# A change to a kernel

A Trainium2 kernel in Tile. Each change is traced through the code before it is run; then its result is given, and at the end why.

## The inputs

From the reference program:

~~~python
D_MODEL = 2048
BATCH = 1
SEQ = 256
DEPTH = 1
HEAD_DIM = 128
ROPE_THETA = 10000.0
Q_BLOCK = 128
NEG_INF = -1e30
FOX_HEADS = 6
NSA_HEADS = 4
CMP_LEN = 32
CMP_STRIDE = 16
CMP_HIDDEN = 256
SLC_LEN = 64
SLC_TOPN = 16
WIN = 512
SLC_FORCE = 1e4
DSA_HEADS = 6
DSA_KV_RANK = 256
IDX_HEADS = 16
IDX_DIM = 64
IDX_TOPK_MAX = 256
D_FF = ((8 * D_MODEL + 3 * 256 - 1) // (3 * 256)) * 256
PLE_DIM = 256
ALPHA = (2 * DEPTH) ** 0.25
BETA = (8 * DEPTH) ** -0.25
IN_COLS = sum(w for _, w in SPLITS)
kernel_name = 'hybrid_fox_nsa_dsa_deepnorm'
_drawn_inputs = setup_inputs
def setup_inputs(seed: int = 0) -> dict:
    key = jax.random.key(seed)
    ks = jax.random.split(key, 24)
    L, D = DEPTH, D_MODEL
    cw = CMP_LEN * HEAD_DIM
    def nrm(k, shape, s):
        return jax.random.normal(k, shape, jnp.float32) * s
    return {
        'x': nrm(ks[0], (BATCH, SEQ, D), 1.0),
        'p': nrm(ks[1], (DEPTH, BATCH, SEQ, PLE_DIM), 1.0),
        'w_in': nrm(ks[2], (L, D, IN_COLS), D ** -0.5),
        'fox_f_bias': 3.0 + nrm(ks[3], (L, FOX_HEADS), 0.5),
        'nsa_pe_k': nrm(ks[4], (L, CMP_LEN, HEAD_DIM), 0.1),
        'nsa_pe_v': nrm(ks[5], (L, CMP_LEN, HEAD_DIM), 0.1),
        'nsa_cmp_k1': nrm(ks[6], (L, cw, CMP_HIDDEN), cw ** -0.5),
        'nsa_cmp_k2': nrm(ks[7], (L, CMP_HIDDEN, HEAD_DIM), CMP_HIDDEN ** -0.5),
        'nsa_cmp_v1': nrm(ks[8], (L, cw, CMP_HIDDEN), cw ** -0.5),
        'nsa_cmp_v2': nrm(ks[9], (L, CMP_HIDDEN, HEAD_DIM), CMP_HIDDEN ** -0.5),
        'dsa_kv_norm': 1.0 + nrm(ks[10], (L, DSA_KV_RANK), 0.02),
        'dsa_kv_up': nrm(ks[11], (L, DSA_KV_RANK, 2 * HEAD_DIM), DSA_KV_RANK ** -0.5),
        'w_br_fox': nrm(ks[12], (L, FOX_HEADS * HEAD_DIM, D), (FOX_HEADS * HEAD_DIM) ** -0.5),
        'w_br_nsa': nrm(ks[13], (L, NSA_HEADS * HEAD_DIM, D), (NSA_HEADS * HEAD_DIM) ** -0.5),
        'w_br_dsa': nrm(ks[14], (L, DSA_HEADS * HEAD_DIM, D), (DSA_HEADS * HEAD_DIM) ** -0.5),
        'w_out': nrm(ks[15], (L, D, D), BETA * D ** -0.5),
        'ln1_g': 1.0 + nrm(ks[16], (L, D), 0.02),
        'ln1_b': nrm(ks[17], (L, D), 0.02),
        'w_ffn_in': nrm(ks[18], (L, D, 2 * D_FF), BETA * D ** -0.5),
        'w_ffn_out': nrm(ks[19], (L, D_FF, D), BETA * D_FF ** -0.5),
        'ln2_g': 1.0 + nrm(ks[20], (L, D), 0.02),
        'ln2_b': nrm(ks[21], (L, D), 0.02),
        'w_ple_in': nrm(ks[22], (L, PLE_DIM, D), BETA * PLE_DIM ** -0.5),
        'w_ple_gate': nrm(ks[23], (L, D, D), D ** -0.5),
    }
def setup_inputs(seed=0):
    import zlib
    import numpy as np
    out = dict(_drawn_inputs(seed))
    spreads = {}
    factors = {'nsa_pe_k': 8.0,
     'nsa_pe_v': 7.818,
     'nsa_cmp_k1': 3.347,
     'nsa_cmp_k2': 3.238,
     'dsa_kv_norm': 8.0,
     'ln1_g': 8.341,
     'ln1_b': 8.123,
     'ln2_g': 8.657,
     'ln2_b': 8.327,
     'fox_f_bias': 3.867}
    for name, (base, spread) in spreads.items():
        noise = np.random.default_rng([zlib.crc32(name.encode()), seed]).standard_normal(out[name].shape)
        drawn = base * np.exp(spread * noise) if base else spread * noise
        out[name] = jnp.asarray(drawn.astype(out[name].dtype))
    for name, factor in factors.items():
        out[name] = (out[name] * factor).astype(out[name].dtype)
    return out
~~~

## The kernel

This version passes the check below. Parts that the changes do not touch are left out, as marked.

~~~python
import math
from contextlib import ExitStack, nullcontext
import numpy as np
import concourse.bass as bass
import concourse.tile as tile
from concourse import mybir
from concourse._compat import with_exitstack
F32 = mybir.dt.float32
F32R = mybir.dt.float32r
AF = mybir.ActivationFunctionType
ALU = mybir.AluOpType
P = 128
S = 256
DM = 2048
KT = DM // P
DFF = 5632
HD = 128
SCALE = HD ** -0.5
ALPHA = 2.0 ** 0.25
NEG = -1e30
BIG = 3e38
WIDTH, TICKS, YS, YC = 3, 3, 2, 3
LONG1, LONG2, LONG3 = 8, 4, 5
WARM = 9
BEFORE = 4
SEVEN_GATES = (1, 2, 4, 5, 6)
SEVEN, SEVEN_MORE, SEVEN_MIX, SEVEN_OUT = (2, 4, 6), (2, 4, 5, 6), (2, 4, 6), (2, 4, 7, 9, 12, 14, 16)
STAY, AHEAD = 1, 1
SEVEN_MOST = (2, 3, 4, 5, 6)
PREPARED, PREPARE_FROM = (tuple((c, 2) for c in range(2, 8)), ((1, 2), (8, 2), (9, 2), (10, 2))), 12
NCMP = 15
PSUM = bass.MemoryType.PSUM
_W = [
    ("fox_q", 768), ("fox_k", 768), ("fox_v", 768), ("fox_f", 6),
    ("nsa_q", 512), ("nsa_kc", 128), ("nsa_vc", 128), ("nsa_ks", 128), ("nsa_vs", 128),
    ("nsa_kw", 128), ("nsa_vw", 128), ("nsa_g", 12),
    ("dsa_q", 768), ("dsa_ckv", 256), ("idx_q", 1024), ("idx_k", 64), ("idx_w", 16),
    ("gate", 6144),
]
_OFF, _o = {}, 0
for _n, _w in _W:
    _OFF[_n] = (_o, _w)
    _o += _w
def _cols(name, a=0, b=None):
    o, w = _OFF[name]
    return (o + a, o + (w if b is None else b))
CHUNKS = {
# ... lines 48 to 57 left out
CONST = {}
def _const_array():
    parts, at = [], 0
    def add(name, a):
        nonlocal at
        full = np.zeros((P, a.shape[1]), np.float32)
        full[: a.shape[0]] = a
        CONST[name] = (at, a.shape[1])
        at += a.shape[1]
        parts.append(full)
    i = np.arange(P)
    causal = np.where(i[None, :] <= i[:, None], 0.0, NEG).astype(np.float32)
    def tables(dim):
        inv = np.float32(1.0) / (np.float32(10000.0) ** (np.arange(0, dim, 2, dtype=np.float32) / np.float32(dim)))
        ang = np.arange(S, dtype=np.float32)[:, None] * inv[None, :].astype(np.float32)
        return np.cos(ang).astype(np.float32), np.sin(ang).astype(np.float32)
# ... lines 74 to 79 left out
    add("tri", (i[:, None] <= i[None, :]).astype(np.float32))
    CONST["first"] = (0, at)
    for h in range(2):
        add(f"cos{h}", np.concatenate([c[h * P:(h + 1) * P]] * 2, 1))
        add(f"sin{h}", s[h * P:(h + 1) * P])
    CONST["second"] = (0, at)
    add("mask", np.concatenate([causal, np.zeros((P, P), np.float32), causal], 1))
    ends = np.arange(NCMP) * 16 + 31
# ... lines 88 to 96 left out
_CONSTS = _const_array()
@with_exitstack
def build(ctx: ExitStack, tc: tile.TileContext, A: dict):
    nc = tc.nc
    PE, DVE, ACT, POOL = nc.tensor, nc.vector, nc.scalar, nc.gpsimd
    keep = ctx.enter_context(tc.tile_pool(name="keep", bufs=1))
    wp = ctx.enter_context(tc.tile_pool(name="wp", bufs=4))
    k4 = ctx.enter_context(tc.tile_pool(name="k4", bufs=16))
    gp = ctx.enter_context(tc.tile_pool(name="gp", bufs=3))
    acc = ctx.enter_context(tc.tile_pool(name="acc", bufs=4, space=PSUM))
    scp = ctx.enter_context(tc.tile_pool(name="scp", bufs=4, space=PSUM))
    dram = ctx.enter_context(tc.tile_pool(name="dram", bufs=10, space=bass.MemoryType.DRAM))
    prepared = {}
    ident = keep.tile([P, P], F32, name="ident")
    def acc_tile():
        return acc.tile([P, 512], F32, name="acc")
    def sc_tile():
        return scp.tile([P, 512], F32, name="sc")
    split_last, loaded = [], [None, None]
    def halves(src, hi, lo):
        split_last[:] = [ACT.activation(hi, src, AF.Copy).ins, DVE.tensor_sub(lo, src, hi.bitcast(F32)).ins]
    def weight_group(src, nk, w, pool=None):
        raw = wp.tile([P, 1024], F32, name="raw", bufs=3)
        if pool is None:
            hi = wp.tile([P, 1024], F32R, name="whi")
            lo = wp.tile([P, 1024], F32R, name="wlo")
        elif callable(pool):
            hi, lo = pool()
        else:
            hi, lo = (pool.tile([P, 1024], F32R, name=f"w{x}4", tag="k4") for x in "hl")
# ... lines 127 to 130 left out
        return v(hi), v(lo)
    side, beside, now, newest = [], [], [0], [None]
    def add(gen, *after):
        task = {"gen": gen, "after": after, "done": False, "at": 0}
        side.append(task)
        return task
    def tick():
        now[0] += 1
        for t in [t for t in beside if t["at"] <= now[0]]:
            try:
                t["at"] = now[0] + (next(t["gen"]) or 1)
            except StopIteration:
                beside.remove(t)
        active = [t for t in side if all(u["done"] for u in t["after"])][:WIDTH]
        for t in [t for t in active if t["at"] <= now[0]][:TICKS]:
            try:
                t["at"] = now[0] + (next(t["gen"]) or 1)
            except StopIteration:
                t["done"] = True
                side.remove(t)
    def on_the_side(gen):
        add(gen)["at"] = now[0] + next(gen)
    first = [None, 0]
    def behind():
        first[1] -= 1
        return tc.issue_after(first[0]) if first[0] is not None and first[1] < 0 else nullcontext()
    def gemm(src, X, kt, w, sizes=(), spare=(), between=None, parts=1, rider=None, bank=None):
        ps = [(bank or acc_tile)() for _ in range(1 + parts)]
        cols = [[(ps[0][:, :w], slice(0, w))], []]
        for i in range(parts):
            cols[1].append((ps[1 + i][:, :w // parts], slice(i * w // parts, (i + 1) * w // parts)))
        nk = 1
        while nk * 2 * w <= 1024 and nk < 8:
            nk *= 2
        rest, at = list(sizes), 0
        while at < kt:
            W = []
            sizes = rest.pop(0) if rest else [nk]
            many = len(sizes) > 4
            for g, n in enumerate(sizes):
                n = min(n, kt - at)
                pool = spare[g] if many and g < len(spare) else None
                with behind():
                    hi, lo = weight_group(src[:, at:at + n, :], n, w, pool)
                W.append((at, n, hi, lo))
                at += n
            newest[0] = lo[:, 0, :]
            if rider and at == 3 * nk:
                with tc.issue_after(split_last[0]), tc.issue_after(split_last[1]):
                    rider()
            for half in range(2):
                if half and not rest and at == kt and between:
                    between(ps)
                c = slice(half * P, (half + 1) * P)
# ... lines 185 to 194 left out
    class Forms:
        def __init__(self, pool, other):
            self.t, self.later, self.pool, self.other = {}, {}, pool, other
        def put(self, p, X, pool=None, tag="k4"):
            t = (pool or self.pool).tile([P, 2, 4, P], F32R, name="xf", tag=tag)
# ... lines 200 to 202 left out
            s = self.other.tile([P, 8, P], F32, name="xs", tag="k4")
# ... lines 204 to 214 left out
        def __call__(self, p, j):
            return self.t[p][:, 0, j, :], self.t[p][:, 1, j, :]
    def pair_gemm(a, b, X, F, seven, kt, pool, banks, mid=None, out=None, slots=None, defer=False, long=0, spare=(),
                  between=None, riders={}, ahead=None, behind_=None, loads_behind=None, prepared={}):
        own, other = banks
        c = [[own() for _ in range(2)] for _ in range(2)]
        m = {}
        hs = [slice(0, P), slice(P, S)]
        np_, last = kt // 2, max(seven)
        def product(o, x, w, first=False, stop=False):
            (xh, xl), (h, l) = x, w
            PE.matmul(o, xh, h, start=first, stop=False)
            PE.matmul(o, xl, h, start=False, stop=False)
            PE.matmul(o, xh, l, start=False, stop=stop)
        def split(src, name, pool):
            n = src.shape[1]
            hi, lo = (pool.tile([P, 2, 512], F32R, name=f"w{name}{x}", tag="k4" if pool is slots else f"w{name}{x}")
                      for x in ("hi", "lo"))
            halves(src, hi[:, :n, :], lo[:, :n, :])
            return [(hi[:, i, :], lo[:, i, :]) for i in range(n)]
        def leave():
            t = [(out[j] if out else g_tile)() for j in range(2)]
            e = [[t[j][:, h, :] for j in range(2)] for h in range(2)]
            ACT.copy(e[0][0], m[1])
            DVE.tensor_add(e[0][1], e[0][0], m[6])
            DVE.tensor_add(e[1][0], e[0][1], m[7])
            DVE.tensor_add(e[1][1], e[1][0], m[5])
            DVE.tensor_add(e[0][1], e[0][1], m[5])
            return [[(mid or (lambda h, j, o: o))(h, j, e[h][j]) for j in range(2)] for h in range(2)]
        def load(p):
            if p == 0 and ahead:
                ra = rb = raw = None
            elif slots:
                rb, ra = (slots.tile([P, 2, 512], F32, name=f"raw{x}", tag="k4") for x in "ba")
                raw = None
            else:
                raw = pool.tile([P, 4, 512], F32, name="raw8", bufs=3)
                rb, ra = raw[:, 0:2, :], raw[:, 2:4, :]
            if p in prepared:
                nc.sync.dma_start(raw[:, 1:2, :], b[:, 2 * p + 1:2 * p + 2, :])
                loaded[0] = nc.sync.dma_start(ra, a[:, 2 * p:2 * p + 2, :]).ins
            elif rb is not None:
                with tc.issue_after(loads_behind) if loads_behind is not None else nullcontext():
                    nc.sync.dma_start(rb, b[:, 2 * p:2 * p + 2, :])
                    loaded[0] = nc.sync.dma_start(ra, a[:, 2 * p:2 * p + 2, :]).ins
            x = [[tuple(t[:, hs[h]] for t in X(2 * p + k)) for k in range(2)] for h in range(2)]
            for q in F.later.pop(p, [p + 1] if p + 1 in seven and p + 1 not in F.t else []):
                F.put(q, X)
            return ra, rb, raw, x
        def plain(p, h, x, w):
            for j in range(2):
                for k in range(2):
                    product(c[h][j], x[h][k], w[j][k], p == 0 and k == 0, p == np_ - 1 and k == 1)
        def finals(halves_=(0, 1)):
            for h in halves_:
                for j in range(2):
                    DVE.tensor_add(e[h][j], e[h][j], c[h][j])
            return e
        for p in range(np_ - long):
# ... lines 274 to 286 left out
            if p in prepared:
                t = [pool.tile([P, 2, 512], F32R, name=f"wt{x}") for x in ("hi", "lo", "hi", "lo")]
                for i in range(4):
                    nc.sync.dma_start(t[i].bitcast(F32), prepared[p][:, 2 * i:2 * i + 2, :])
                (t3, t1), (t2, t4) = [(t[0][:, i, :], t[1][:, i, :]) for i in range(2)], [(t[i][:, 0, :], t[i][:, 1, :]) for i in (2, 3)]
                b11, b21 = split(ra, "", wp)
                b22, = split(rb[:, 1:2, :], "", wp)
            else:
                with tc.issue_after(behind_) if behind_ is not None and not m else nullcontext():
                    t = [wp.tile([P, 1024], F32, name="raw", bufs=3).rearrange("p (k w) -> p k w", k=2) for _ in range(2)]
# ... lines 297 to 319 left out
        if long:
            W = []
            for i, p in enumerate(range(np_ - long, np_)):
                ra, rb, _, x = load(p)
                name, q = spare[i - 2] if i >= 2 else ("", wp)
                W.append((p, x, [split(ra, name, q), split(rb, name, q)]))
            for h in range(2):
                for p, x, w in W:
# ... lines 328 to 334 left out
    class Halves:
        raw = {}
        def __init__(self, *pools):
            self.t = []
            for pool in pools:
                self.add(pool)
        def add(self, pool):
            self.t.append(tuple(pool.tile([P, 4, S], F32R, name=f"k4{x}", tag="k4") for x in "hl"))
        def __call__(self, k):
            h, l = self.t[k // 4]
            return h[:, k % 4, :], l[:, k % 4, :]
        def put(self, k, n, half, src, hi_from=None):
            h, l = self.t[k // 4]
            c = slice(half * P, (half + 1) * P)
            halves(src, h[:, k % 4:k % 4 + n, c], l[:, k % 4:k % 4 + n, c])
    def to_dmajor(X, k0, src, half, raw=None, bank=None):
        tp = (bank or sc_tile)()
        for i in range(4):
            PE.transpose(tp[:, i * P:(i + 1) * P], src[:, i * P:(i + 1) * P], ident)
        tp = tp.rearrange("p (n t) -> p n t", n=4)
        if X is not None:
            X.put(k0, 4, half, tp)
        if raw is not None:
            raw(half, k0, tp)
    def g_tile():
        return gp.tile([P, 2, 512], F32, name="g", tag="g")
    def gates(n):
        G = {}
        for b, name in enumerate(("fox", "nsa")):
            ps = gemm(A["gate"][b * 4 + n], X, KT, 512)
            G[name] = g_tile()
            for h in range(2):
                ACT.activation(G[name][:, h, :], ps[h], AF.Sigmoid)
        return G
    with ExitStack() as at:
        ka = at.enter_context(tc.tile_pool(name="ka", bufs=7))
        cp = at.enter_context(tc.tile_pool(name="cp", bufs=1))
        tm = at.enter_context(tc.tile_pool(name="tm", bufs=2))
        sm = at.enter_context(tc.tile_pool(name="sm", bufs=4))
        ones = cp.tile([P, P], F32, name="ones")
# ... lines 375 to 378 left out
        X = Halves(*[k4] * 4)
        x_at = [0]
        def load_x(k):
            while x_at[0] <= k:
                k0 = x_at[0]
                n = 1 if k0 < 2 else 2
                raw = tm.tile([P, 2, S], F32, name="ra", bufs=4)
                nc.sync.dma_start(raw[:, :n], A["xT"][:, k0:k0 + n, :])
                h, l = X.t[k0 // 4]
                b = slice(k0 % 4, k0 % 4 + n)
                halves(raw[:, :n], h[:, b, :], l[:, b, :])
                x_at[0] = k0 + n
        def X_first(k):
            load_x(k)
            return X(k)
        cst = cp.tile([P, _CONSTS.shape[1]], F32, name="cst")
        C = {n: cst[:, a:a + w] for n, (a, w) in CONST.items()}
        gkv = cp.tile([P, 256], F32, name="gkv")
        fbias = cp.tile([P, 6], F32, name="fbias")
        peT = cp.tile([P, 2, 32], F32, name="peT")
        kvup = cp.tile([P, 2, 256], F32, name="kvup")
        cmp2 = cp.tile([P, 2, 2, P], F32, name="cmp2")
        half_c = cp.tile([P, 2], F32, name="half_c")
        n1, n2 = CONST["first"][1], CONST["second"][1]
        def load(tile, src, part=None):
            t = tile if part is None else tile[:, part]
            corner = t
            while len(corner.shape) > 2:
                corner = corner[:, 0]
            POOL.tensor_copy(corner[:1, :1], newest[0].bitcast(F32)[:1, :1])
            nc.sync.dma_start(t, src if part is None else src[:, part])
        def load_first():
            load(cst, A["consts"], slice(0, n1))
            load(gkv, A["dsa_kv_norm"].partition_broadcast(P))
            load(fbias, A["fox_f_bias"].partition_broadcast(P))
            DVE.tensor_copy(ident, C["ident"])
            POOL.memset(half_c, -0.5)
        def load_rest():
            load(kvup, A["kvup"])
            yield
            load(cst, A["consts"], slice(n1, n2))
            yield 3
            load(cst, A["consts"], slice(n2, cst.shape[1]))
            yield 3
            load(peT, A["peT"])
            load(cmp2, A["cmp2"])
        def bc_heads(t, nh):
            return t.unsqueeze(1).broadcast_to([t.shape[0], nh, t.shape[1]])
        def rope(src, nh, d, cos, sin, out):
            n = src.shape[0]
            h = d // 2
            tb = tm.tile([P, 512], F32, name="rb", bufs=1)
            s3 = src.rearrange("p (n d) -> p n d", n=nh)
            o3 = out.rearrange("p (n d) -> p n d", n=nh)
            b3 = tb[:n, :nh * d].rearrange("p (n d) -> p n d", n=nh)
            DVE.tensor_tensor(o3, s3, bc_heads(cos, nh), op=ALU.mult)
            DVE.tensor_tensor(b3[:, :, :h], s3[:, :, h:], bc_heads(sin, nh), op=ALU.mult)
            DVE.tensor_tensor(b3[:, :, h:], s3[:, :, :h], bc_heads(sin, nh), op=ALU.mult)
            DVE.tensor_sub(o3[:, :, :h], o3[:, :, :h], b3[:, :, :h])
            DVE.tensor_add(o3[:, :, h:], o3[:, :, h:], b3[:, :, h:])
        def transposed(src, dst, copy=None):
            n = src.shape[1] // P
            tp = sc_tile()
            for i in range(n):
                PE.transpose(tp[:, i * P:(i + 1) * P], src[:, i * P:(i + 1) * P], ident)
            (copy or ACT.copy)(dst, tp[:, :n * P].rearrange("p (n t) -> p n t", n=n))
        def softmax(qT, kT, mask, gate, out):
# ... lines 446 to 448 left out
            p = tm.tile([P, 384], F32, name="p", bufs=3)
            nm = sm.tile([P, 2], F32, name="nm")
            rs = sm.tile([P, 2], F32, name="rs")
            for h, c in enumerate((slice(0, P), slice(P, 384))):
                DVE.tensor_tensor_reduce(p[:, c], ps[:, c], mask[:, c], scale=-SCALE, scalar=BIG,
                                         op0=ALU.add, op1=ALU.min, accum_out=nm[:, h:h + 1])
                ACT.activation(p[:, c], p[:, c], AF.Exp, bias=nm[:, h:h + 1], scale=-1.0,
                               accum_out=rs[:, h:h + 1])
            rr = sm.tile([P, 2], F32, name="rr")
            DVE.reciprocal(rr, rs)
            if gate is not None:
                DVE.tensor_mul(rr, rr, gate)
            for h, c in enumerate((slice(0, P), slice(P, 384))):
                DVE.tensor_scalar(p[:, c], p[:, c], rr[:, h:h + 1], None, op0=ALU.mult)
            yield YS
# ... lines 464 to 467 left out
        def probs():
            return tm.tile([P, 384], F32, name="pT", bufs=4)
        def values(po, v, pT, start, stop):
            PE.matmul(po[:, 0:S], v(0), pT[:, 0:S], start=start, stop=False)
            PE.matmul(po[:, P:S], v(1), pT[:, S:384], start=False, stop=stop)
        def put_o(hl, po):
            halves(po[:, :S], *hl)
        def chunk(name, **kw):
            w = sum(b - a for a, b in CHUNKS[name])
            return gemm(A["att_" + name], kw.pop("x", X), KT, w, **kw)
        hs = [slice(0, P), slice(P, S)]
        nsT = ka.tile([P, 4, S], F32, name="nsT", tag="ka")
        dkT = ka.tile([P, 4, S], F32, name="dkT", tag="ka")
        vt = ka.tile([P, 2, 512], F32, name="vt", tag="ka")
        ssq = cp.tile([P, 2], F32, name="ssq")
        rms = cp.tile([P, 2], F32, name="rms")
        zs = cp.tile([P, 2, 98], F32, name="zs")
        g_nsa = cp.tile([P, 12, 2], F32, name="g_nsa")
        cum = cp.tile([P, 2, 6], F32, name="cum")
        lf = cp.tile([P, 4, 2, 6], F32, name="lf")
        sel = cp.tile([P, 384], F32, name="sel")
        work = cp.tile([P, 384], F32, name="work")
        cmpv = cp.tile([NCMP, P], F32, name="cmpv")
        cmpk = cp.tile([P, NCMP], F32, name="cmpk")
        pc8 = cp.tile([P, 8, NCMP], F32, name="pc8")
        mx = cp.tile([P, 3, 8], F32, name="mx")
        O = Halves(*[k4] * 4)
        blk = [None, None]
        R = {}
        def ra():
            return tm.tile([P, 512], F32, name="ra", bufs=4)
        def rc():
            return tm.tile([P, P], F32, name="rc")
        def after_c1(ps):
# ... lines 502 to 509 left out
            for h in range(2):
# ... lines 511 to 514 left out
                first[:] = [DVE.scalar_tensor_tensor(t[:, :256], ps[h][:, :256], rms[:, h:h + 1], gkv,
                                                     op0=ALU.mult, op1=ALU.mult).ins, BEFORE]
                ts.append(t)
            yield YC
            nT = ka.tile([P, 4, S], F32, name="nT", tag="ka")
# ... lines 520 to 554 left out
        def values_c(ps):
            t = ra()
            for h in range(2):
                ACT.copy(t[:, hs[h]], ps[h][:, 384:512])
            yield
            tp = sc_tile()
            for h in range(2):
                PE.transpose(tp[:, hs[h]], t[:, hs[h]], ident)
            ACT.copy(nsT[:, 3, :], tp[:, :S])
        def blocks(j):
            raw = nsT[:, 2 + j, :]
            win = bass.AP(tensor=raw.tensor, offset=raw.offset, ap=[list(raw.ap[0]), [1, 32], [16, NCMP]])
            b = ka.tile([P, 32, 32], F32, name=f"blk{j}", tag="ka")
            POOL.memset(b[:, :, NCMP:], 0.0)
            DVE.tensor_tensor(b[:, :, :NCMP], win, peT[:, j, :].unsqueeze(2).broadcast_to([P, 32, NCMP]), op=ALU.add)
            blk[j] = b
        def queries(ps, nh, d, dst):
            w = nh * d
            pre = "i" if d == 64 else ""
            ts = []
            for h in range(2):
                t = ra()
                rope(ps[h][:, :w], nh, d, C[f"{pre}cos{h}"], C[f"{pre}sin{h}"], t[:, :w])
                ts.append(t)
            yield
            for h in range(2):
                transposed(ts[h][:, :w], dst(h))
                yield
        def key_queries(ps):
            ts = []
            for h in range(2):
                t = ra()
                rope(ps[h], 4, P, C[f"cos{h}"], C[f"sin{h}"], t)
                ts.append(t)
            yield
            for h in range(2):
                tp = sc_tile()
                for i in range(4):
                    PE.transpose(tp[:, i * P:(i + 1) * P], ts[h][:, i * P:(i + 1) * P], ident)
                tv = tp.rearrange("p (n t) -> p n t", n=4)
                ACT.copy(dkT[:, 0:2, hs[h]], tv[:, 0:2, :])
                DVE.tensor_copy(nsT[:, 0:2, hs[h]], tv[:, 2:4, :])
                yield
        def index_scores(i, q):
            if i == 0:
                POOL.tensor_copy(work, C["mask"])
            for j in range(4):
                ts = []
                for e in range(2):
# ... lines 604 to 607 left out
                    t = tm.tile([P, 384], F32, name="ri")
                    ACT.activation(t[:, :384], pi[:, :384], AF.Relu)
                    head = 2 * (4 * i + j) + e
                    for h, c in enumerate((slice(0, P), slice(P, 384))):
                        DVE.scalar_tensor_tensor(work[:, c], t[:, c], zs[:, h, 64 + head:65 + head], work[:, c],
                                                 op0=ALU.mult, op1=ALU.add)
                yield
        def choose():
            m8 = sm.tile([P, 8], F32, name="m8")
            for c in (slice(0, P), slice(P, 384)):
                for r in range(8):
                    DVE.max(m8, work[:, c])
                    DVE.match_replace(out=work[:, c], in_to_replace=m8, in_values=work[:, c], imm_value=-BIG)
                    if r % 4 == 3:
                        yield
            DVE.tensor_scalar(sel, work, -2e38, NEG, op0=ALU.is_gt, op1=ALU.mult)
            DVE.tensor_tensor(sel, sel, C["mask"], op=ALU.min)
        def dsa_head(n, qT):
            pT = probs()
            yield from softmax(qT, dkT[:, 2, :], sel, None, pT)
            yield
            po = sc_tile()
            values(po, lambda b: vt[:, b, 256:384], pT, True, True)
            put_o(O(10 + n), po)
        def compress(j):
            blocks(j)
            yield
            ph = sc_tile()
            for g in range(0, 8, 2):
                ws = []
                for i in range(2):
                    w = g_tile().rearrange("p a (b n) -> p (a b) n", n=256)
                    nc.sync.dma_start(w, A["cmp1"][j, :, (g + i) * 4:(g + i + 1) * 4, :])
                    ws.append(w)
                yield
                for i in range(2):
                    for l in range(4):
                        PE.matmul(ph[32 * l:32 * (l + 1), :256], blk[j][:, (g + i) * 4 + l, :], ws[i][:, l, :],
                                  start=(g + i == 0), stop=(g + i == 7), tile_position=(0, 32 * l))
                yield
            hid = tm.tile([P, 256], F32, name="hid", bufs=1)
            ACT.copy(hid, ph[:, :256])
            yield
            pg = sc_tile()
            for n in range(2):
                PE.matmul(pg[:, n * 16:n * 16 + NCMP], hid[:, n * P:(n + 1) * P], C["four"],
                          start=True, stop=True)
            x = sm.tile([P, 2, NCMP], F32, name="gx")
            u = sm.tile([P, 2, NCMP], F32, name="gu")
            DVE.tensor_copy(x, pg[:, :32].rearrange("p (n c) -> p n c", n=2)[:, :, :NCMP])
            DVE.tensor_mul(u, x, x)
            DVE.tensor_mul(u, u, x)
            DVE.scalar_tensor_tensor(u, u, 0.044715, x, op0=ALU.mult, op1=ALU.add)
            ACT.activation(u, u, AF.Tanh, scale=math.sqrt(2.0 / math.pi))
            DVE.tensor_scalar(u, u, 1.0, 0.5, op0=ALU.add, op1=ALU.mult)
            DVE.tensor_mul(u, u, x)
            yield 2
            pv = sc_tile()
            for n in range(2):
                PE.matmul(pv[:NCMP, :P], u[:, n, :], cmp2[:, j, n, :], start=(n == 0), stop=(n == 1))
            if j == 1:
                DVE.tensor_copy(cmpv, pv[:NCMP, :P])
                return
            t = rc()
            rope(pv[:NCMP, :P], 1, P, C["cosc"][:NCMP, :], C["sinc"][:NCMP, :], t[:NCMP, :P])
            yield
            tp = sc_tile()
            PE.transpose(tp[:, :NCMP], t[:NCMP, :P], ident[:NCMP, :NCMP])
            DVE.tensor_copy(cmpk, tp[:, :NCMP])
# ... lines 677 to 694 left out
        def nsa_head(n, nq):
# ... lines 696 to 702 left out
            pcT = tm.tile([NCMP, S], F32, name="pcT")
# ... lines 704 to 710 left out
        def fox_head(n, ps):
            t = tm.tile([P, 2, 256], F32, name="rf")
            fq = ka.tile([P, 3, S], F32, name="fq", bufs=2)
# ... lines 714 to 723 left out
            bias = tm.tile([P, 384], F32, name="fb")
# ... lines 725 to 734 left out
            put_o(O(4 + n), po)
        def run(gen, *after):
            n = next(gen) or 1
            t = add(gen, *after)
            t["at"] = now[0] + n
            return t
        def later_load():
            yield 7
            load_first()
        def prepare(jobs, pool, tag, after=None):
            while after and not T[after]["done"]:
                yield 1
            for c, p in jobs:
                rb, ra, t = (pool.tile([P, 2, 512], F32, name=f"pre{x}", tag=tag) for x in "bat")
                for r, n in ((rb, 11 + c), (ra, c)):
                    nc.sync.dma_start(r, A["ffn_in"][n][:, 2 * p:2 * p + 2, :])
                yield 3
                DVE.tensor_sub(t[:, 0, :], rb[:, 0, :], rb[:, 1, :])
                DVE.tensor_sub(t[:, 1, :], rb[:, 0, :], ra[:, 0, :])
                DVE.tensor_sub(rb[:, 1, :], rb[:, 1, :], t[:, 1, :])
                DVE.tensor_sub(ra[:, 1, :], ra[:, 1, :], rb[:, 1, :])
                yield 1
                for i, r in enumerate((rb, ra)):
                    halves(t[:, i, :], r[:, 0, :].bitcast(F32R), t[:, i, :].bitcast(F32R))
                yield 1
                d = prepared.setdefault(c, {})[p] = dram.tile([P, 8, 512], F32, name="pre")
                for i, r in enumerate((rb, ra)):
                    nc.sync.dma_start(d[:, i:i + 1, :], r[:, 0:1, :])
                nc.sync.dma_start(d[:, 2:4, :], t)
                yield 2
                for r in (rb, ra):
                    halves(r[:, 1, :], r[:, 0, :].bitcast(F32R), r[:, 1, :].bitcast(F32R))
                yield 1
                for i, r in enumerate((rb, ra)):
                    nc.sync.dma_start(d[:, 4 + 2 * i:6 + 2 * i, :], r)
                yield 1
        T = {}
        beside.append({"gen": prepare(PREPARED[0], k4, "k4"), "at": PREPARE_FROM})
        lf_task = add(later_load())
        ps = chunk("c1", x=X_first, sizes=[[1], [1]])
        assert lf_task["done"]
        T["c1"] = run(after_c1(ps))
        lc = add(load_rest())
        iq = []
        for i in range(2):
            ps = chunk(f"c{2 + i}")
            q = ka.tile([P, 4, S], F32, name="iq", tag="ka")
            T[f"q{i}"] = run(queries(ps, 8, 64, lambda h, q=q: q[:, :, hs[h]]))
            T[f"i{i}"] = add(index_scores(i, q), T[f"q{i}"], T["c1"], lc)
        T["choose"] = add(choose(), T["i0"], T["i1"])
        T["k"] = add(compress(0), T["c1"], lc)
        ps = chunk("c4")
        dq = ka.tile([P, 4, S], F32, name="dq", tag="ka")
        T["dq"] = run(queries(ps, 4, P, lambda h: dq[:, :, hs[h]]))
        for n in range(4):
            add(dsa_head(n, dq[:, n, :]), T["dq"], T["choose"], T["c1"])
        ps = chunk("c6")
        T["vc"] = run(values_c(ps))
        nq = ka.tile([P, 4, S], F32, name="nq", tag="ka")
        T["nq"] = run(queries(ps, 3, P, lambda h: nq[:, 0:3, hs[h]]))
        T["v"] = add(compress(1), T["k"], T["vc"])
        beside.append({"gen": prepare(PREPARED[1], gp, "g", "v"), "at": 0})
        ps = chunk("c5")
        T["kq"] = run(key_queries(ps))
        for n in range(2):
            add(dsa_head(4 + n, dkT[:, n, :]), T["kq"], T["choose"])
        ps = chunk("c7")
        for h in range(2):
            ACT.copy(vt[:, h, 0:256], ps[h][:, P:384])
        T["nq3"] = run(queries(ps, 1, P, lambda h: nq[:, 3:4, hs[h]]))
        T["pc"] = add(compressed_probs(nq), T["nq"], T["nq3"], T["k"])
        for n in range(4):
            add(nsa_head(n, nq), T["pc"], T["kq"], T["v"])
        for n in range(6):
# ... lines 809 to 811 left out
        first[0] = None
        while side or beside:
            tick()
    part = ctx.enter_context(ExitStack())
    mp = part.enter_context(tc.tile_pool(name="mp", bufs=5, side="right", reuse_waits="tile"))
    gw = ExitStack()
    gq = gw.enter_context(tc.tile_pool(name="gq", bufs=3, reuse_waits="tile"))
    gf = gw.enter_context(tc.tile_pool(name="gf", bufs=4, reuse_waits="tile"))
    F = Forms(gf, mp)
    def two_gates(a, b, *banks, out=None, ahead=None, seven=SEVEN_GATES):
        e = pair_gemm(A["gate"][a], A["gate"][b], X, F, seven, KT, gq, banks, out=out, ahead=ahead)
        for t in e:
            for o in t:
                ACT.activation(o, o, AF.Sigmoid)
        return [[t[j] for t in e] for j in range(2)]
    def held():
        return mp.tile([P, 2, 512], F32, name="held", tag="k4")
    dsa = {}
    first_weights = []
    def split_first(a, b, pool):
        if pool is k4:
            raw = [pool.tile([P, 2, 512], F32, name="wr4", tag="k4") for _ in range(2)]
        else:
            t = pool.tile([P, 4, 512], F32, name="raw8", bufs=3)
# ... lines 836 to 839 left out
        for r in raw:
            hi, lo = (wp.tile([P, 2, 512], F32R, name=f"w{x}", tag=f"w{x}") for x in ("hi", "lo"))
            halves(r, hi, lo)
            first_weights.append([(hi[:, k, :], lo[:, k, :]) for k in range(2)])
    def gates_of(n):
        if n:
            fox, nsa = two_gates(n, 4 + n, acc_tile, sc_tile, ahead=first_weights, seven=SEVEN_GATES if n < 3 else SEVEN_MORE)
        else:
            fox, nsa = ([G0[name][:, h, :] for h in range(2)] for name in ("fox", "nsa"))
        if n % 2 == 0:
            dsa[n], dsa[n + 1] = two_gates(8 + n, 9 + n, sc_tile, acc_tile, out=(held, g_tile if n else held),
                                              seven=SEVEN_MORE if n else SEVEN_GATES)
        return {"fox": fox, "nsa": nsa, "dsa": dsa[n]}
    mixT, mixes = Halves(), {}
    branch_banks = [dict(zip(("dsa", "nsa", "fox"), b)) for b in (
        (acc_tile, acc_tile, sc_tile), (sc_tile, acc_tile, sc_tile), (acc_tile, acc_tile, sc_tile), (sc_tile, sc_tile, acc_tile))]
    def keep_mix(n, mix):
        put, done = None, lambda h, k0, tp: ACT.copy(mixes[n][:, :, h * P:(h + 1) * P], tp)
        if n in (1, 2):
            mixes[n] = mp.tile([P, 4, S], F32, name="mix", tag="k4")
        else:
            mixT.add(k4b if n else mp)
            put, done = mixT, None
        yield 1 if n < 3 else 2
        for h in range(2):
            to_dmajor(put, 4 * n, mix[h], h, done, acc_tile if n == 3 else sc_tile)
    F.put(SEVEN_GATES[0], X, gp, "g")
    for p in SEVEN_GATES[1:]:
        F.put(p, X)
    for n in range(4):
        G = gates_of(n)
        if n == 3:
            gw.close()
            yp = ctx.enter_context(tc.tile_pool(name="yp", bufs=8, reuse_waits="tile"))
            st = ctx.enter_context(tc.tile_pool(name="st", bufs=2, reuse_waits="tile"))
            ep = ctx.enter_context(tc.tile_pool(name="ep", bufs=2, reuse_waits="tile"))
            k4b = part.enter_context(tc.tile_pool(name="k4b", bufs=10, reuse_waits="tile"))
# ... lines 877 to 881 left out
            F = Forms(k4, k4)
# ... lines 883 to 885 left out
        split_next = [lambda n=n: split_first(A["gate"][n], A["gate"][4 + n], gq) for n in (1, 2, 3)]
        split_next.append(lambda: split_first(A["w_out"][0], A["w_out"][1], k4))
        for name, kt, k0 in (("dsa", 6, 10), ("nsa", 4, 0), ("fox", 6, 4)):
            ps = gemm(A["br_" + name][n], lambda k: O(k0 + k), kt, 512, bank=branch_banks[n][name],
# ... lines 890 to 897 left out
    Y = [[yp.tile([P, 512], F32, name="y") for _ in range(4)] for _ in range(2)]
    mhalf = keep.tile([P, 1], F32, name="mhalf")
    POOL.memset(mhalf, -0.5)
    def residual(n, h, ps, old, stats):
        DVE.scalar_tensor_tensor(Y[h][n], old, ALPHA, ps[h], op0=ALU.mult, op1=ALU.add)
        DVE.bn_stats(stats[h][:, n, :], Y[h][n])
    def new_stats():
        return [st.tile([P, 4, 6], F32, name=f"stats{h}") for h in range(2)]
    def params(g, b, pool, after=None):
        out = []
        for n in range(4):
            t = pool.tile([P, 2, 512], F32, name="gb", tag="k4")
            if after is not None:
                POOL.tensor_copy(t[:1, :, :1], after.bitcast(F32)[:1, :2].unsqueeze(2))
            for i, a in enumerate((g, b)):
                nc.gpsimd.dma_start(t[:, i, :], A[a][n * 512:(n + 1) * 512].partition_broadcast(P))
            out.append(t)
        return out
    def gated_input(pool, at, ep):
        pT = tuple(pool.tile([P, 2, S], F32R, name=f"pT{x}", tag="k4") for x in "hl")
        pr = g_tile()
        nc.sync.dma_start(pr[:, 0, :], A["pT"].rearrange("p k t -> p (k t)"))
        halves(pr[:, 0, :], pT[0].rearrange("p k t -> p (k t)"), pT[1].rearrange("p k t -> p (k t)"))
        for n in range(at, at + 2):
            ps = gemm(A["ple_in"][n], lambda k: (pT[0][:, k, :], pT[1][:, k, :]), 2, 512)
            e = ep.tile([P, 2, 512], F32, name="ple", tag="k4")
            for h in range(2):
                ACT.copy(e[:, h, :], ps[h])
            E.append(e)
    def layer_norm(h, stats, gb, T):
        mv = st.tile([P, 2], F32, name="mv")
        rstd = st.tile([P, 1], F32, name="rstd")
        DVE.bn_aggr(mv, stats[h])
        DVE.tensor_scalar(rstd, mv[:, 1:2], 1e-5, None, op0=ALU.add)
        POOL.tensor_tensor(rstd, rstd, mhalf, op=ALU.pow)
        for n in range(4):
            y = Y[h][n]
            DVE.scalar_tensor_tensor(y, y, mv[:, 0:1], gb[n][:, 0, :], op0=ALU.subtract, op1=ALU.mult)
            DVE.scalar_tensor_tensor(y, y, rstd, gb[n][:, 1, :], op0=ALU.mult, op1=ALU.add)
            to_dmajor(T, 4 * n, y, h)
# ... lines 938 to 942 left out
            def load_old():
                with tc.issue_after(loaded[0]):
                    o.extend(old(j) for j in range(2))
            def mid(h, j, e):
                DVE.scalar_tensor_tensor(Y[h][j], o[j][h], ALPHA, e, op0=ALU.mult, op1=ALU.add)
                return Y[h][j]
            finals = pair(mid, {SEVEN_MIX[0] + 1: load_old})
            def rider():
                if extra_at:
                    finals()
                for h in range(2):
                    for j in range(2):
                        DVE.bn_stats(stats[h][:, j, :], Y[h][j])
# ... lines 956 to 972 left out
            def first_half(ps):
                residual(n, 0, ps, o[0], stats)
                T()
                layer_norm(0, stats, gb, T.x)
# ... lines 977 to 980 left out
        def __init__(self, pool):
            self.x, self.pool = Halves(), pool
        def __call__(self):
            for _ in range(4):
                self.x.add(self.pool)
    def x_tile(n):
        t = k4b.tile([P, 2, 512], F32, name="xt", tag="k4")
        nc.sync.dma_start(t, A["x"][:, :, n * 512:(n + 1) * 512].rearrange("h p c -> p h c"))
        return t[:, 0, :], t[:, 1, :]
    E = []
    later = Later(k4)
    add_and_norm(A["w_out"], mixT, KT, x_tile, lambda: params("ln1_g", "ln1_b", k4b, newest[0]),
                 lambda: gated_input(k4, 0, ep), later, LONG1, lambda: [k4] * (LONG1 - 4),
                 pair=lambda mid, riders: pair_gemm(A["w_out"][0], A["w_out"][1], mixT, F, SEVEN_MIX, KT, None, (sc_tile, acc_tile), mid, riders=riders, slots=k4, defer=True, ahead=first_weights,
                                               behind_=last_mix, loads_behind=loaded[1]),
                 extra_at=2)
    hT = later.x
    actT = Halves()
    def first_chunk():
        g = g_tile()
        ps = gemm(A["ffn_in"][0], hT, KT, 512, sizes=[[2] * LONG3], spare=[k4b] * (LONG3 - 4))
        for h in range(2):
            ACT.activation(g[:, h, :], ps[h], AF.Silu)
        ps = gemm(A["ffn_in"][11], hT, KT, 512)
        for h in range(2):
            DVE.tensor_mul(g[:, h, :], g[:, h, :], ps[h])
        return [g[:, h, :] for h in range(2)]
    def next_chunk(c, pool, banks):
        e = pair_gemm(A["ffn_in"][c], A["ffn_in"][11 + c], hT, F, SEVEN if c == 1 else SEVEN_MOST, KT, pool, banks,
                      prepared=prepared.get(c, {}))
        for g, u in e:
            ACT.activation(g, g, AF.Silu)
            DVE.tensor_mul(g, g, u)
        return [g for g, _ in e]
    spilled = {}
    def keep_act(c, g, bank):
        if c < STAY:
            actT.add(k4)
            put, done = actT, None
        else:
            t = fa.tile([P, 4, S], F32, name="act")
# ... lines 1022 to 1025 left out
        if c >= STAY:
            spilled[c] = dram.tile([P, 4, S], F32, name="actd")
# ... lines 1028 to 1030 left out
    fw = ctx.enter_context(tc.tile_pool(name="fw", bufs=4))
    fa = ctx.enter_context(tc.tile_pool(name="fa", bufs=1))
    F = Forms(k4, k4)
    on_the_side(keep_act(0, g, acc_tile))
    for p in SEVEN:
        F.put(p, hT)
    F.later[4] = [p for p in SEVEN_MOST if p not in SEVEN]
    for c in range(1, 11):
        banks = (sc_tile, acc_tile) if c % 2 else (acc_tile, sc_tile)
        on_the_side(keep_act(c, next_chunk(c, fw, banks), banks[0]))
    class Acts:
        def __init__(self):
            self.t, self.raw = list(actT.t), {}
        def __call__(self, k):
            for c in range(len(self.t), min(k // 4 + AHEAD + 1, 11)):
                raw = self.raw[c] = g_tile().rearrange("p h (k t) -> p (h k) t", t=S)
                nc.sync.dma_start(raw, spilled[c])
                self.t.append(Halves(k4).t[0])
                halves(raw, *self.t[c])
            return Halves.__call__(self, k)
    stats = new_stats()
    F = Forms(k4, k4)
    later, gb = Later(k4), []
    def out_pair(n, banks, **kw):
        def mid(h, j, e):
            DVE.scalar_tensor_tensor(Y[h][n + j], Y[h][n + j], ALPHA, e, op0=ALU.mult, op1=ALU.add)
            return Y[h][n + j]
        pair_gemm(A["ffn_out"][n], A["ffn_out"][n + 1], Acts(), F, SEVEN_OUT, 44, fw, banks, mid, **kw)
    def add_stats(h, n):
        for j in range(2):
            DVE.bn_stats(stats[h][:, n + j, :], Y[h][n + j])
    def first_half():
        add_stats(0, 2)
        later()
        layer_norm(0, stats, gb, later.x)
# ... lines 1066 to 1074 left out
    def gated(n, h, c, o, s):
        ACT.activation(s, o, AF.Sigmoid)
        gated_sum(n, h, c, s)
    def gated_sum(n, h, c, s):
        DVE.tensor_mul(s, s, E[n][:, h, c])
        DVE.tensor_add(s, s, Y[h][n][:, c])
        nc.sync.dma_start(A["out"][h, :, n * 512 + c.start:n * 512 + c.stop], s)
    def group_tiles():
        t = fw.tile([P, 4, 512], F32R, name="raw8", bufs=3)
        return [t[:, i:i + 2, :].rearrange("p k w -> p (k w)") for i in (0, 2)]
    all_ = slice(0, 512)
    ps = gemm(A["ple_gate"][0], h2T, KT, 512, sizes=[[2] * LONG3], spare=[group_tiles] * (LONG3 - 4))
    last_split = list(split_last)
    s0 = g_tile()
    for h in range(2):
        ACT.activation(s0[:, h, :], ps[h], AF.Sigmoid)
    def first_sum():
        with tc.issue_after(split_last[1]):
            for h in range(2):
                gated_sum(0, h, all_, s0[:, h, :])
    F = Forms(k4, k4)
    with tc.issue_after(last_split[0]), tc.issue_after(last_split[1]):
        for p in SEVEN:
            F.put(p, h2T)
    finals = pair_gemm(A["ple_gate"][1], A["ple_gate"][2], h2T, F, SEVEN, KT, fw, (sc_tile, acc_tile), defer=True,
                       riders={1: first_sum})
    def rider():
        for h, e in enumerate(finals()):
            for j in range(2):
                gated(1 + j, h, all_, e[j], e[j])
    ps = gemm(A["ple_gate"][3], h2T, KT, 512, sizes=[[2]] * 5 + [[2, 2, 2]], parts=2, rider=rider)
    s = g_tile()
    w = 512 // (len(ps) - 1)
    for h, c, o in [(0, all_, ps[0])] + [(1, slice(i * w, (i + 1) * w), o) for i, o in enumerate(ps[1:])]:
        gated(3, h, c, o[:, :c.stop - c.start], s[:, h, c])
def _tiles(w, width):
    k, n = w.shape
    return np.ascontiguousarray(w.reshape(k // P, P, n // width, width).transpose(2, 1, 0, 3))
def _pack(i):
# ... lines 1114 to 1121 left out
    for n in ("fox", "nsa", "dsa"):
        d["br_" + n] = _tiles(i["w_br_" + n][0], 512)
    for n in ("out", "ffn_in", "ffn_out", "ple_in", "ple_gate"):
        d["w_out" if n == "out" else n] = _tiles(i["w_" + n][0], 512)
    x = i["x"][0]
# ... lines 1127 to 1137 left out
def kernel(**inputs):
    import concourse.bacc as bacc
    from concourse.bass_utils import run_bass_kernel_spmd
    nc = bacc.Bacc("TRN2", target_bir_lowering=False, num_devices=1)
    arrays = _pack(inputs)
    A = {n: nc.dram_tensor(n, a.shape, mybir.dt.from_np(a.dtype), kind="ExternalInput").ap() for n, a in arrays.items()}
    A["out"] = nc.dram_tensor("out", (2, P, DM), F32, kind="ExternalOutput").ap()
    with tile.TileContext(nc) as tc:
        build(tc, A)
    r = run_bass_kernel_spmd(nc, [arrays], core_ids=[0])
    return r.results[0]["out"].reshape(1, S, DM)
~~~

## The check

Each version is built for the chip and then run in the instruction-level simulator with its race detector on. The run must end, and the outputs must be finite and agree with the reference within bounds. A version can fail by a data race, a semaphore race, a deadlock, NaN or inf, wrong values, a read of memory that it has not written, or a refusal by the build. The simulator fills memory that was never written with NaN and refuses most reads of bytes that still belong to an earlier tile. Tile gives a tile its slot at its first write; tiles of one tag take their slots in the order in which the code first writes them, while other ready work may be reordered; a deadlock over slots is found when the kernel is built.

## Change 1, to the kernel above

~~~diff
--- before.py
+++ after.py
@@ -27,7 +27,7 @@
 SEVEN, SEVEN_MORE, SEVEN_MIX, SEVEN_OUT = (2, 4, 6), (2, 4, 5, 6), (2, 4, 6), (2, 4, 7, 9, 12, 14, 16)
 STAY, AHEAD = 1, 1
 SEVEN_MOST = (2, 3, 4, 5, 6)
-PREPARED, PREPARE_FROM = (tuple((c, 2) for c in range(2, 8)), ((1, 2), (8, 2), (9, 2), (10, 2))), 12
+PREPARED, PREPARE_FROM = (((4, 2), (5, 2)), ((6, 2), (7, 2), (8, 2)), ((9, 2), (10, 2))), 26
 NCMP = 15
 PSUM = bass.MemoryType.PSUM
 _W = [
@@ -748,22 +748,25 @@
                 rb, ra, t = (pool.tile([P, 2, 512], F32, name=f"pre{x}", tag=tag) for x in "bat")
                 for r, n in ((rb, 11 + c), (ra, c)):
                     nc.sync.dma_start(r, A["ffn_in"][n][:, 2 * p:2 * p + 2, :])
-                yield 3
+                yield 6
                 DVE.tensor_sub(t[:, 0, :], rb[:, 0, :], rb[:, 1, :])
                 DVE.tensor_sub(t[:, 1, :], rb[:, 0, :], ra[:, 0, :])
+                yield 1
                 DVE.tensor_sub(rb[:, 1, :], rb[:, 1, :], t[:, 1, :])
                 DVE.tensor_sub(ra[:, 1, :], ra[:, 1, :], rb[:, 1, :])
                 yield 1
                 for i, r in enumerate((rb, ra)):
                     halves(t[:, i, :], r[:, 0, :].bitcast(F32R), t[:, i, :].bitcast(F32R))
+                    yield 1
                 yield 1
                 d = prepared.setdefault(c, {})[p] = dram.tile([P, 8, 512], F32, name="pre")
                 for i, r in enumerate((rb, ra)):
                     nc.sync.dma_start(d[:, i:i + 1, :], r[:, 0:1, :])
                 nc.sync.dma_start(d[:, 2:4, :], t)
-                yield 2
+                yield 3
                 for r in (rb, ra):
                     halves(r[:, 1, :], r[:, 0, :].bitcast(F32R), r[:, 1, :].bitcast(F32R))
+                    yield 1
                 yield 1
                 for i, r in enumerate((rb, ra)):
                     nc.sync.dma_start(d[:, 4 + 2 * i:6 + 2 * i, :], r)
@@ -793,7 +796,8 @@
         nq = ka.tile([P, 4, S], F32, name="nq", tag="ka")
         T["nq"] = run(queries(ps, 3, P, lambda h: nq[:, 0:3, hs[h]]))
         T["v"] = add(compress(1), T["k"], T["vc"])
-        beside.append({"gen": prepare(PREPARED[1], gp, "g", "v"), "at": 0})
+        for i, (pool, tag) in enumerate(((gp, "g"), (ka, "ka"))):
+            beside.append({"gen": prepare(PREPARED[1 + i], pool, tag, "v"), "at": 0})
         ps = chunk("c5")
         T["kq"] = run(key_queries(ps))
         for n in range(2):
@@ -1006,7 +1010,7 @@
             DVE.tensor_mul(g[:, h, :], g[:, h, :], ps[h])
         return [g[:, h, :] for h in range(2)]
     def next_chunk(c, pool, banks):
-        e = pair_gemm(A["ffn_in"][c], A["ffn_in"][11 + c], hT, F, SEVEN if c == 1 else SEVEN_MOST, KT, pool, banks,
+        e = pair_gemm(A["ffn_in"][c], A["ffn_in"][11 + c], hT, F, SEVEN if c == 1 else SEVEN_MOST if c in prepared else SEVEN_MORE, KT, pool, banks,
                       prepared=prepared.get(c, {}))
         for g, u in e:
             ACT.activation(g, g, AF.Silu)
~~~

### Trace

1. The diff, in order.
 - `PREPARED` becomes three lists (chunks 4,5; 6,7,8; 9,10; all with p=2). Chunks 1, 2 and 3 lose preparation, and `PREPARE_FROM` goes from 12 to 26.
 - `prepare` gets longer and additional yields; its tiles rb, ra, t and its DRAM tile "pre" are unchanged.
 - Two tasks now follow "v": one in `gp`/"g", one in `ka`/"ka".
 - `next_chunk` uses `SEVEN_MORE` for a chunk outside `prepared`, other than c=1.

2. Do the new yields split a hazardous sequence? The subtractions still run as t0=rb0-rb1, t1=rb0-ra0, rb1-=t1, ra1-=rb1. The first `halves` writes rb0 and t0; the second writes ra0 and t1. Neither reads what the other writes. `d[:, i]` and `d[:, 2:4]` are stored after both. The later splits touch r0 and r1 after those stores are issued, and Tile orders that overwrite behind the DMA read. Same values result. `split_last` is overwritten more often, but its printed readers run after the attention drain.

3. Tick arithmetic. An old job took 3+1+1+2+1+1=9 ticks. A new one takes 6+1+1+(1+1+1)+3+(1+1+1)+1=18. On `k4`, old starts were 12, 21, ..., 57; new starts are 26 and 44.

4. Can `k4` run out? It has 16 slots: X holds 8 and O finally holds 8. A job needs three, so it must first-write before more than five O tiles are live. DSA heads fill O groups 2 and 3, which is four tiles, leaving four. The new last start, 44, is earlier than the old 57, so the job meets no more O tiles than before by this count.

5. Can "g" run out? `gp` has three slots and a job wants all three. The starts after "v" are +0, +18, +36, against +0, +9, +18, +27 before. `G0` holds two g tiles until mixing; were it written before the last job's loads, the third tile would never come. The line that fills `G0` and the tick positions in `gemm` are left out. At w=512, `nk` is 2, so a gemm has eight groups and sixteen halves. With at least one tick a group, c5, c7 and six fox chunks give 64 ticks after c6.

6. Placing "v" there: `compress(1)` yields about 11 times, and with `WIDTH` 3 it sits behind some DSA heads. A completion 15 to 25 ticks after c6 puts the last "g" first write near 51 to 61. If `gates(0)` stands after the fox chunks, its first sigmoid comes a further gemm later, at 72 or more. With a tick per half the gap doubles. This holds on that estimate, not on a printed line.

7. Does the `ka` task fit? The slots are [P,4,S] F32 = 4096 bytes; a pre tile [P,2,512] is also 4096. There are seven slots. Long-lived are nsT, dkT, vt, dq, nq: five. blk1 is last read inside `compress(1)`, before the task begins, and blk0 earlier. So rb and ra have two slots; t takes dq's slot if needed. dq is released by `dsa_head` 0 to 3, which need "choose" and "c1" but nothing from `prepare`. fq has its own tag. No printed dependency leads back, so a full pool delays the task without a cycle. Job 2 reuses job 1's slots after its stores.

8. Are the tiles safe when `ka` closes? `while side or beside: tick()` drains both generators inside the `with`; later pools opened over that space are under Tile's release tracking.

9. Chunks 1 to 3: `prepared.get(c, {})` is empty, so `load` takes the `rb is not None` branch and fills all of raw8. p=2 then goes through the ordinary seven-product path, which p=4 and p=6 already use in the same pool. Parts of it are left out.

10. Are the forms present? `F.put` made 2, 4, 6; `F.later[4]` adds 3 and 5 during c=1. For c=2, `SEVEN_MORE`=(2,4,5,6) is a subset, and p=3 goes to `plain`, which reads X directly. For c=4 to 10, 3 is in F.t. `max(seven)` remains 6.

11. DRAM "pre" tiles number 7, and each is read by a chunk whose `prepared[c][2]` was set before the drain ended. Chunk 2 and 3 arithmetic uses fewer seven-product steps, so rounding should not worsen.

12. Weighing: the riskiest new access is the three `ka` tiles, closed by the release of blk1 and, if needed, dq, with neither waiting on `prepare`. The residual risk is a slot deadlock on "g" if `G0` precedes the third job; tick estimates put it after. The forecast is a pass.

Verdict before the run: it passes the check (chance of passing: 80 in 100).

### Result

The version passed the check. It also gave the right result on a Trainium2 chip.

## Why change 1 passed

A near version deadlocked:

~~~text
DeadlockException: Deadlock detected!
Tile preb_3146 (needed by I-3149, InstDMACopy from kernel.py::750) is waiting for a slot of tag 'g' of pool 'gp' (bufs=3); all of that tag's slots are held by prea_2640, preb_2639, pret_2641.
Tile pret_2245 (needed by I-2517, InstTensorTensor from kernel.py::752) is waiting for a slot of tag 'k4' of pool 'k4' (bufs=16); all of that tag's slots are held by k4h_100, k4h_102, k4h_104, k4h_106, k4h_130, k4h_134, k4h_136, k4l_101, k4l_103, k4l_105, k4l_107, k4l_131, k4l_135, k4l_137, prea_2244, preb_2243.
[cut]
~~~

From that version to this one:

~~~diff
--- before.py
+++ after.py
@@ -28,5 +28,5 @@
 STAY, AHEAD = 1, 1
 SEVEN_MOST = (2, 3, 4, 5, 6)
-PREPARED, PREPARE_FROM = (((3, 2), (4, 2), (5, 2)), ((6, 2), (7, 2), (8, 2)), ((9, 2), (10, 2))), 30
+PREPARED, PREPARE_FROM = (((4, 2), (5, 2)), ((6, 2), (7, 2), (8, 2)), ((9, 2), (10, 2))), 26
 NCMP = 15
 PSUM = bass.MemoryType.PSUM
~~~

The delicate place is `k4`, with 16 slots. X keeps 8, and each O group that has been written keeps 2, since both are read after attention. A `prepare` job needs three more, and its `t` is first written only by `DVE.tensor_sub(t[:, 0, :], rb[:, 0, :], rb[:, 1, :])`, after `yield 6`.

Each job now takes 18 ticks. From 26, two jobs start at 26 and 44, so the last `t` is written at tick 50. The earlier passing kernel wrote its last at 57+3=60 and still found a slot.

The near version had three jobs from 30: starts at 30, 48 and 66, last `t` at 72. Its message lists 14 `k4h`/`k4l` tiles, which is X's 8 and likely three O groups, plus `prea_2244` and `preb_2243`. That makes 16, so `pret_2245` has no slot, and its own job holds the two that could come free. That it was the third job is likely; the message does not number it.

The `g` wait is likely downstream: the `gp` list is the same in both versions. The deciding line is `PREPARED, PREPARE_FROM`. The rule, from the check and the message, is that a slot is taken at first write and held until release.

The trace in hindsight. The forecast was right. Step 4 decided it, on the counts of step 3: 16 slots less X's 8 and four O tiles leaves four for a job's three, and the last start of 44 precedes the old 57. Two steps hold a false particular, though neither turns the forecast. Step 6 takes the start of the third `g` job for its last first write: its `t` is first written six ticks later, near 57 to 67 on the same estimate, still before 72. Step 2 says that `split_last` is overwritten more often, but `prepare` now runs 7 jobs of four `halves` calls where it ran 10. Step 12 ranked `ka` and "g" as the main risks, whereas the near run shows the tight margin on `k4`, which step 4 had closed. Steps 5 and 6 rested on the unprinted `G0` line and on tick positions inside `gemm`; the pass settles that the "g" jobs fit. Step 7's unseen users of `ka` are likewise settled for this version. Step 9's seven-product path, partly left out, gave right values in the simulator and on the chip.

To carry over. When side work that borrows slots from a shared tag is respaced with yields, compute the tick of each job's last first write, not only its start, and compare it with when the tag's long-lived tiles are first written.
